# A change to a kernel

A Trainium2 kernel in Tile. Each change is traced through the code before it is run; then its result is given, and at the end why.

## The inputs

From the reference program:

~~~python
D_MODEL = 1024
BATCH = 1
SEQ = 512
DEPTH = 2
GRID_W = 64
CTX_LEN = 256
N_MIXERS = 3
EPS = 1e-6
ROPE_BASE = 10000.0
Q_BLOCK = 128
N_MOD = 6
MLA_HEADS = 8
MLA_NOPE = 128
MLA_ROPE = 64
MLA_V = 128
MLA_Q_RANK = 384
MLA_KV_RANK = 256
HG_HEADS = 8
HG_DK = D_MODEL // HG_HEADS
HG_DV = D_MODEL // HG_HEADS
HG_CHUNK = 64
DF_HEADS = 8
DF_DQK = D_MODEL // (2 * DF_HEADS)
DF_DV = 2 * DF_DQK
D_FF = -(-(8 * D_MODEL) // (3 * 256)) * 256
N_MLA = (DEPTH + N_MIXERS - 1) // N_MIXERS
N_HG = (DEPTH + N_MIXERS - 2) // N_MIXERS
N_DF = DEPTH // N_MIXERS
kernel_name = 'hybrid_mla_hgrn2_diffattn_dit'
_drawn_inputs = setup_inputs
def setup_inputs(seed: int = 0) -> dict:
    key = jax.random.key(seed)
    ks = iter(jax.random.split(key, 40))
    D = D_MODEL
    def nrm(shape, scale):
        return scale * jax.random.normal(next(ks), shape, jnp.float32)
    def gain(shape):
        return 1.0 + nrm(shape, 0.02)
    return {
        'x': nrm((BATCH, SEQ, D), 1.0),
        'c': nrm((BATCH, D), 1.0),
        'ctx': nrm((BATCH, CTX_LEN, D), 1.0),
        'c_ctx': nrm((D,), 1.0),
        'ada_w': nrm((DEPTH, D, N_MOD * D), 0.5 * D ** -0.5),
        'ada_b': nrm((DEPTH, N_MOD * D), 0.02),
        'norm1_w': gain((DEPTH, D)),
        'norm2_w': gain((DEPTH, D)),
        'ffn_w1': nrm((DEPTH, D, D_FF), D ** -0.5),
        'ffn_w3': nrm((DEPTH, D, D_FF), D ** -0.5),
        'ffn_w2': nrm((DEPTH, D_FF, D), D_FF ** -0.5),
        'mla_w_in': nrm((N_MLA, D, MLA_Q_RANK + MLA_KV_RANK + MLA_ROPE), D ** -0.5),
        'mla_q_norm_w': gain((N_MLA, MLA_Q_RANK)),
        'mla_kv_norm_w': gain((N_MLA, MLA_KV_RANK)),
        'mla_w_uq': nrm((N_MLA, MLA_Q_RANK, MLA_HEADS * (MLA_NOPE + MLA_ROPE)), MLA_Q_RANK ** -0.5),
        'mla_w_ukv': nrm((N_MLA, MLA_KV_RANK, MLA_HEADS * (MLA_NOPE + MLA_V)), MLA_KV_RANK ** -0.5),
        'mla_qn_w': gain((N_MLA, MLA_NOPE)),
        'mla_qr_w': gain((N_MLA, MLA_ROPE)),
        'mla_kn_w': gain((N_MLA, MLA_NOPE)),
        'mla_kr_w': gain((N_MLA, MLA_ROPE)),
        'mla_w_o': nrm((N_MLA, MLA_HEADS * MLA_V, D), (MLA_HEADS * MLA_V) ** -0.5),
        'hg_w_in': nrm((N_HG, D, 5 * D), D ** -0.5),
        'hg_lb_logits': nrm((DEPTH, 2, D), 1.0),
        'hg_o_norm_w': gain((N_HG, HG_DV)),
        'hg_w_o': nrm((N_HG, D, D), D ** -0.5),
        'df_w_qkv': nrm((N_DF, D, 3 * D), D ** -0.5),
        'df_qn_w': gain((N_DF, DF_DQK)),
        'df_kn_w': gain((N_DF, DF_DQK)),
        'df_lambda': nrm((N_DF, 4, DF_DQK), 0.1),
        'df_sub_norm_w': gain((N_DF, DF_DV)),
        'df_w_o': nrm((N_DF, D, D), D ** -0.5),
    }
def setup_inputs(seed=0):
    import zlib
    import numpy as np
    out = dict(_drawn_inputs(seed))
    spreads = {}
    factors = {'ctx': 3.735,
     'norm1_w': 7.12,
     'norm2_w': 6.379,
     'mla_q_norm_w': 8.0,
     'mla_kv_norm_w': 8.0,
     'mla_qn_w': 8.0,
     'mla_qr_w': 8.0,
     'mla_kn_w': 8.0,
     'mla_kr_w': 8.0,
     'hg_o_norm_w': 24.232}
    for name, (base, spread) in spreads.items():
        noise = np.random.default_rng([zlib.crc32(name.encode()), seed]).standard_normal(out[name].shape)
        drawn = base * np.exp(spread * noise) if base else spread * noise
        out[name] = jnp.asarray(drawn.astype(out[name].dtype))
    for name, factor in factors.items():
        out[name] = (out[name] * factor).astype(out[name].dtype)
    return out
~~~

## The kernel

This version passes the check below. Parts that the changes do not touch are left out, as marked.

~~~python
import math
from contextlib import ExitStack
import numpy as np
import concourse.bass as bass
import concourse.tile as tile
from concourse import mybir
from concourse.masks import make_identity
F32 = mybir.dt.float32
F32R = mybir.dt.float32r
AF = mybir.ActivationFunctionType
ALU = mybir.AluOpType
AX = mybir.AxisListType
PSUM = bass.MemoryType.PSUM
P = 128
D = 1024
KD = D // P
NL = 512
NC_ = 256
NT = NL + NC_
TT = NT // P
LT = NL // P
FF = 2816
KF = FF // P
H = 8
DN = 128
DR = 64
QR = 384
KVR = 256
EPS = 1e-6
SCALE = 1.0 / math.sqrt(DN + DR)
NEXP = "natural_log_exp_and_others"
SEGS = ((0, 0, NL), (1, NL, NT))
HALF = ((0, 0, NL // 2), (0, NL // 2, NL))
VEC_N1, VEC_N2, VEC_AB, VEC_LB, VEC_ON = 0, 16, 32, 128, 160
VEC_LEN = 161
BC_Q, BC_KV, BC_QN, BC_KN, BC_QR, BC_KR = 0, 384, 640, 768, 896, 960
BC_LEN = 1024
RING = 1024
BT = 3
ADA_HEAD = ((16,), (), (20,), (), (24,), (), (28,), (32, 36, 48, 52, 56, 60))
ADA_HG = ((), (), (), (), (), (), (), (24, 28, 32, 36))
RB = BT * 320
NB3 = BT * 384
class Kernel:
    def __init__(self, tc, a, out, dbg=None):
        self.tc, self.nc, self.a, self.out = tc, tc.nc, a, out
        self.dbg = dbg or {}
        self.ahead = {}
        self.turn = 0
    def pool(self, es, name, bufs=1, space=None, side=None):
        kw = {"reuse_waits": "tile"}
        if space is not None:
            kw["space"] = space
        if side is not None:
            kw["side"] = side
        return es.enter_context(self.tc.tile_pool(name=name, bufs=bufs, **kw))
    def weight(self, name, idx, c0, c1):
        nc = self.nc
        key = (name, idx, c0, c1)
        if key in self.ahead:
            return self.ahead.pop(key)
        src, n = self.a[name][(*idx, slice(None), slice(c0, c1))], c1 - c0
        w = self.ring.tile([P, RING], F32, tag="wf", name="wf", bufs=4)
        hi = self.ring.tile([P, RING], F32R, tag="wh", name="wh", bufs=3)
        lo = self.ring.tile([P, RING], F32R, tag="wl", name="wl", bufs=3)
        nc.sync.dma_start(out=w[:, :n], in_=src)
        nc.scalar.copy(hi[:, :n], w[:, :n])
        nc.gpsimd.tensor_sub(lo[:, :n], w[:, :n], hi[:, :n].bitcast(F32))
        return hi, lo
    def fetch(self, *key):
        self.ahead[key] = self.weight(*key)
    def mm3(self, out, terms):
        nc, n = self.nc, len(terms)
        for i, ((lh, ll), (rh, rl)) in enumerate(terms):
            nc.tensor.matmul(out, lhsT=lh, rhs=rh, start=(i == 0), stop=False)
            nc.tensor.matmul(out, lhsT=lh, rhs=rl, start=False, stop=False)
            nc.tensor.matmul(out, lhsT=ll, rhs=rh, start=False, stop=(i == n - 1))
    def mm3m(self, outs):
        nc = self.nc
        n = len(outs[0][1])
        for i in range(n):
            for out, terms in outs:
                (lh, ll), (rh, rl) = terms[i]
                nc.tensor.matmul(out, lhsT=lh, rhs=rh, start=(i == 0), stop=False)
                nc.tensor.matmul(out, lhsT=lh, rhs=rl, start=False, stop=False)
                nc.tensor.matmul(out, lhsT=ll, rhs=rh, start=False, stop=(i == n - 1))
    def build(self):
        nc, a = self.nc, self.a
        with ExitStack() as es:
            self.const = self.pool(es, "const")
            self.ring = self.pool(es, "ring")
            self.setup()
            self.layer0()
    def setup(self):
        nc, a, const = self.nc, self.a, self.const
        ident = const.tile([P, P], F32, name="ident")
        make_identity(nc, ident)
        self.ident = ident
        ones = const.tile([P, P], F32, name="ones")
        nc.vector.memset(ones, 1.0)
        self.ones = ones
        eps = const.tile([P, 1], F32, name="eps")
        nc.vector.memset(eps, EPS)
        self.eps = eps
        vec = const.tile([P, VEC_LEN], F32, name="vec")
        nc.sync.dma_start(out=vec, in_=a["VEC"])
        self.vec = vec
        cc = const.tile([P, KD, 2], F32, name="cc")
        nc.sync.dma_start(out=cc, in_=a["CC"])
        s32 = const.tile([P, KD, 32], F32, name="s32")
        nc.vector.memset(s32, 0.0)
        nc.scalar.activation(s32[:, :, 0:2], cc, AF.Silu)
        self.s32 = s32
        self.lower_bounds()
        self.mod = [const.tile([P, 48, 2], F32, name=f"mod{l}") for l in range(2)]
        self.nsc = {}
    def ada(self, l, u0, n, pool, ps, tag="ada", bufs=1):
        nc = self.nc
        rows_ps = ps.tile([P, 512], F32, tag=tag, name="rows_ps", bufs=bufs)
        for i in range(n):
            w = self.ring.tile([P, RING], F32, tag="wf", name="adaw", bufs=4)
            nc.sync.dma_start(out=w[:, :D], in_=self.a["ADA"][l, u0 + i])
            for k in range(KD):
                j = k % 4
                nc.tensor.matmul(rows_ps[32 * j:32 * j + 32, i * P:(i + 1) * P], lhsT=self.s32[:, k, :],
                                 rhs=w[:, k * P:(k + 1) * P], start=(k < 4), stop=(k >= 4))
        rows = pool.tile([P, 512], F32, tag="adarow", name="rows", bufs=1)
        nc.scalar.copy(rows[:, :n * P], rows_ps[:, :n * P])
        tp = ps.tile([P, 512], F32, tag=tag, name="ada_t", bufs=bufs)
        for i in range(n):
            nc.tensor.transpose(tp[:, i * P:(i + 1) * P], rows[:, i * P:(i + 1) * P], self.ident)
        s = pool.tile([P, 4, 2], F32, tag="adas", name="adas", bufs=2)
        nc.vector.tensor_reduce(s[:, :n], tp[:, :n * P].rearrange("p (u j c) -> p u c j", u=n, j=4)[:, :, 0:2, :], axis=AX.X, op=ALU.add)
        b = self.vec[:, VEC_AB + l * 48 + u0:VEC_AB + l * 48 + u0 + n]
        nc.vector.tensor_tensor(self.mod[l][:, u0:u0 + n, :], s[:, :n], b.unsqueeze(2).broadcast_to([P, n, 2]), op=ALU.add)
    def norm_scale(self, l, which):
        nc = self.nc
        m0 = 8 if which == 0 else 32
        t = self.const.tile([P, KD, 2], F32, name=f"nsc{l}{which}")
        v0 = (VEC_N1 if which == 0 else VEC_N2) + l * KD
        w = self.vec[:, v0:v0 + KD].unsqueeze(2).broadcast_to([P, KD, 2])
        nc.vector.scalar_tensor_tensor(t, self.mod[l][:, m0:m0 + KD, :], 1.0, w, op0=ALU.add, op1=ALU.mult)
        self.nsc[(l, which)] = t
    def sq_add(self, pool, acc, xk, s, k, c0, c1):
        nc = self.nc
        n = c1 - c0
        if k == 0:
            nc.scalar.activation(acc[:, c0:c1], xk, AF.Square)
            return
        sq = pool.tile([P, NL], F32, tag=f"sq{s}", name="sq", bufs=1)
        nc.scalar.activation(sq[:, :n], xk, AF.Square)
        eng = nc.vector if k == KD - 1 else nc.gpsimd
        eng.tensor_add(acc[:, c0:c1], acc[:, c0:c1], sq[:, :n])
    def norm_rb(self, acc, segs, pool, rb, nt):
        nc = self.nc
        rbs = []
        for i, (s, c0, c1) in enumerate(segs):
            n = c1 - c0
            t4 = n // P
            tp = nt()
            for t in range(t4):
                nc.tensor.transpose(tp[:, t * P:(t + 1) * P], acc[:, c0 + t * P:c0 + (t + 1) * P], self.ident)
            r = pool.tile([P, 3, LT], F32, tag=f"nr{i}", name="nr", bufs=1)
            nc.vector.tensor_reduce(r[:, 0, :t4], tp[:, :n].rearrange("p (t f) -> p t f", f=P), axis=AX.X, op=ALU.add)
            self.sqrt_ins = nc.scalar.activation(r[:, 1, :t4], r[:, 0, :t4], AF.Sqrt, scale=1.0 / D, bias=self.eps)
            nc.vector.reciprocal(r[:, 2, :t4], r[:, 1, :t4])
            dg = pool.tile([P, LT, P], F32, tag="dg", name="dg", bufs=1)
            nc.vector.tensor_tensor(dg[:, :t4], self.ident.unsqueeze(1).broadcast_to([P, t4, P]),
                                    r[:, 2, :t4].unsqueeze(2).broadcast_to([P, t4, P]), op=ALU.mult)
            o = rb(i, c0, c1)
            nc.tensor.matmul(o, lhsT=self.ones, rhs=dg[:, :t4].rearrange("p t f -> p (t f)"), start=True, stop=True)
            rbs.append(o)
        return rbs
    def norm(self, l, which, x, rbs, segs, pool, a_hi, a_lo):
        nc = self.nc
        sc = self.nsc[(l, which)]
        sh0 = 0 if which == 0 else 24
        for k in range(KD):
            t = pool.tile([P, NT], F32, tag="nx", name="nx", bufs=2)
            for (s, c0, c1), rb in zip(segs, rbs):
                sh = self.mod[l][:, sh0 + k, s:s + 1]
                nc.vector.scalar_tensor_tensor(t[:, c0:c1], x[s][:, k, c0 - SEGS[s][1]:c1 - SEGS[s][1]], sc[:, k, s:s + 1], rb,
                                               op0=ALU.mult, op1=ALU.mult)
                nc.scalar.activation(a_hi[:, k, c0:c1], t[:, c0:c1], AF.Identity, bias=sh)
                nc.vector.scalar_tensor_tensor(a_lo[:, k, c0:c1], t[:, c0:c1], sh, a_hi[:, k, c0:c1].bitcast(F32),
                                               op0=ALU.add, op1=ALU.subtract)
    def rsqrt(self, out, v, pool, tag):
        nc = self.nc
        sh = [P, v.shape[-1]]
        lg = pool.tile(sh, F32, tag=tag + "l", name="lg", bufs=2)
        nc.scalar.activation(lg, v, AF.Ln, bias=self.eps)
        y = pool.tile(sh, F32, tag=tag + "y", name="y", bufs=2)
        nc.scalar.activation(y, lg, AF.Exp, scale=-0.5)
        h = pool.tile(sh, F32, tag=tag + "h", name="h", bufs=2)
        nc.vector.tensor_scalar(h, v, -0.5, -0.5 * EPS, op0=ALU.mult, op1=ALU.add)
        w = pool.tile(sh, F32, tag=tag + "w", name="w", bufs=2)
        nc.vector.tensor_mul(w, h, y)
        w2 = pool.tile(sh, F32, tag=tag + "x", name="w2", bufs=2)
        nc.vector.tensor_mul(w2, w, y)
        nc.vector.scalar_tensor_tensor(out, w2, 1.5, y, op0=ALU.add, op1=ALU.mult)
    def rope(self, out, m, tab, pool):
        nc = self.nc
        n = m.shape[1]
        r1 = pool.tile([P, n, DR], F32, tag="rp1", name="rp1", bufs=1)
        nc.gpsimd.tensor_mul(r1, m, tab[:, :, 0, :])
        r2 = pool.tile([P, n, DR], F32, tag="rp2", name="rp2", bufs=1)
        v = [x.rearrange("p t (a b c) -> p t a b c", a=2, b=2) for x in (r2, m, tab[:, :, 1, :])]
        for b in range(2):
            nc.gpsimd.tensor_mul(v[0][:, :, :, b, :], v[1][:, :, :, 1 - b, :], v[2][:, :, :, b, :])
        nc.gpsimd.tensor_add(out.rearrange("p t (a c) -> p t a c", a=2), r1.unsqueeze(2).broadcast_to([P, n, 2, DR]),
                             r2.unsqueeze(2).broadcast_to([P, n, 2, DR]))
    def dump(self, name, ap):
        if name in self.dbg:
            self.nc.sync.dma_start(out=self.dbg[name], in_=ap)
    def dumpx(self, name, x):
        if name in self.dbg:
            for s, c0, c1 in SEGS:
                self.nc.sync.dma_start(out=self.dbg[name][:, :, c0:c1], in_=x[s])
    def layer0(self):
        nc, a, tc = self.nc, self.a, self.tc
        es_act = ExitStack()
        self.act = self.pool(es_act, "act")
        with ExitStack() as mla:
            a_hi = self.act.tile([P, KD, NT], F32R, tag="a_hi", name="a_hi")
            a_lo = self.act.tile([P, KD, NT], F32R, tag="a_lo", name="a_lo")
            with ExitStack() as es:
                self.mla_in(es, mla, a_hi, a_lo)
            oT = self.act.tile([P, H, NT], F32, tag="a_hi", name="oT")
# ... lines 229 to 231 left out
        if "stopo" in self.dbg:
            es_act.close()
            return
        with ExitStack() as es0:
            xp = self.pool(es0, "xp", side="right")
            self.p3 = self.pool(es0, "p3", space=PSUM)
            esc = es0.enter_context(ExitStack())
            xcp = self.pool(esc, "xcp", side="right")
            x = [xp.tile([P, KD, NL], F32, name="xl"), xcp.tile([P, KD, NC_], F32, name="xc")]
            for k in range(KD):
                for s, c0, c1 in SEGS:
                    nc.sync.dma_start(out=x[s][:, k, :], in_=a["XT"][:, k, c0:c1])
            with ExitStack() as es:
                ps = self.pool(es, "psm", space=PSUM)
                spool = self.pool(es, "n1s", side="right")
                acc = spool.tile([P, NT], F32, name="acc")
                with ExitStack() as es2:
                    self.mla_out(es2, oT, x, ps, spool, acc)
                es_act.close()
                self.dumpx("xm0", x)
                acc1 = spool.tile([P, NT], F32, name="acc1")
                with ExitStack() as es2:
                    self.ffn(es2, 0, x, SEGS, acc, ps, spool, acc1)
                self.dumpx("xf0", x)
                es_act = es0.enter_context(ExitStack())
                self.act = self.pool(es_act, "act1")
                f_hi = self.act.tile([P, KD, NT], F32R, tag="a_hi", name="f_hi")
                f_lo = self.act.tile([P, KD, NT], F32R, tag="a_lo", name="f_lo")
                self.norm_scale(1, 0)
                with ExitStack() as es2:
                    npool = self.pool(es2, "n1")
                    rbs = self.norm_rb(acc1, SEGS, npool, lambda i, c0, c1: self.bank(ps)[:, :c1 - c0], lambda: self.bank(ps))
                    self.norm(1, 0, x, rbs, SEGS, npool, f_hi, f_lo)
                    for m in (1, 2):
                        self.fetch("HW", (m, 0), 0, 1024)
                    for u in range(16, 24, 4):
                        self.ada(1, u, 4, npool, self.p3, "L", bufs=3)
            self.dump("a1", f_hi.bitcast(F32))
            esc.close()
            with ExitStack() as es:
                self.layer1(es, x, f_hi, f_lo, es_act)
    def mla_in(self, es, mla, a_hi, a_lo):
        nc, a = self.nc, self.a
        st = self.pool(es, "st", side="right")
        bc = st.tile([P, BC_LEN], F32, name="bc")
        rt = st.tile([P, TT, 2, DR], F32, name="rt")
        ktab = st.tile([P, TT, 2, DR], F32, name="ktab")
        w_hi = st.tile([P, KD, 704], F32R, name="w_hi")
        w_lo = st.tile([P, KD, 704], F32R, name="w_lo")
        ps = self.pool(es, "ps_in", bufs=3, space=PSUM)
        with ExitStack() as es1:
            ap = self.pool(es1, "adap")
            x = [ap.tile([P, KD, c1 - c0], F32, name=f"x0{s}") for s, c0, c1 in SEGS]
            for k in range(KD):
                for s, c0, c1 in SEGS:
                    nc.sync.dma_start(out=x[s][:, k, :], in_=a["XT"][:, k, c0:c1])
            for u in range(0, 16, 4):
                self.ada(0, u, 4, ap, ps, "pa", 3)
            acc = ap.tile([P, NT], F32, name="acc")
            for k in range(KD):
                for s, c0, c1 in SEGS:
                    self.sq_add(ap, acc, x[s][:, k, :], s, k, c0, c1)
            self.norm_scale(0, 0)
            rb = ps.tile([P, NT], F32, tag="tp", name="rb", bufs=1)
            rbs = self.norm_rb(acc, SEGS, ap, lambda i, c0, c1: rb[:, c0:c1], lambda: ps.tile([P, NL], F32, tag="pb", name="nt", bufs=3))
            self.norm(0, 0, x, rbs, SEGS, ap, a_hi, a_lo)
        self.dump("a_hi", a_hi.bitcast(F32))
        for k in range(KD):
            w = self.ring.tile([P, RING], F32, tag="wf", name="wf", bufs=4)
            nc.sync.dma_start(out=w[:, :704], in_=a["WIN"][:, k, :])
            nc.scalar.copy(w_hi[:, k, :], w[:, :704])
            nc.gpsimd.tensor_sub(w_lo[:, k, :], w[:, :704], w_hi[:, k, :].bitcast(F32))
        nc.sync.dma_start(out=bc, in_=a["BC"].partition_broadcast(P))
        nc.sync.dma_start(out=rt, in_=a["ROPE"])
        cn = self.pool(mla, "cn")
        cn_hi = cn.tile([P, 5, NT], F32R, name="cn_hi")
        cn_lo = cn.tile([P, 5, NT], F32R, name="cn_lo")
        kr_hh = cn.tile([P, NT], F32R, name="kr_hh")
        kr_lo = cn.tile([P, NT], F32R, name="kr_lo")
        wqk = cn.tile([P, DN], F32, name="wqk")
        qtab = cn.tile([P, TT, 2, DR], F32, name="qtab")
# ... lines 313 to 325 left out
        def proj(ts):
            pab = [(ps.tile([P, QR], F32, tag="pa", name="pa"), ps.tile([P, 320], F32, tag="pb", name="pb")) for _ in ts]
            self.mm3m([(pab[i][j], [((a_hi[:, k, t * P:(t + 1) * P], a_lo[:, k, t * P:(t + 1) * P]),
                                     (w_hi[:, k, c0:c1], w_lo[:, k, c0:c1])) for k in range(KD)])
                       for i, t in enumerate(ts) for j, (c0, c1) in enumerate(((0, QR), (QR, 704)))])
            return pab
        pabs = proj(range(3))
        for t in range(TT):
# ... lines 334 to 337 left out
            ss = tmp.tile([P, 3], F32, tag="ss", name="ss")
            junk = tmp.tile([P, QR], F32, tag="junk", name="junk")
            for i, (src, n) in enumerate(((pa, QR), (pb[:, 0:KVR], KVR), (pb[:, KVR:320], DR))):
                nc.scalar.activation(junk[:, :n], src, AF.Square, scale=1.0 / math.sqrt(n), accum_out=ss[:, i:i + 1])
            r = tmp.tile([P, 3], F32, tag="r", name="r")
            self.rsqrt(r, ss, tmp, "in")
            c = tmp.tile([P, 6, P], F32, tag="c", name="c")
# ... lines 345 to 347 left out
            m = tmp.tile([P, 1, DR], F32, tag="m", name="m")
            nc.vector.tensor_scalar(m[:, 0, :], pb[:, KVR:320], r[:, 2:3], None, op0=ALU.mult)
            self.rope(c[:, 5:6, :], m, ktab[:, t:t + 1], tmp)
            tp = ps.tile([P, 6, P], F32, tag="tp", name="tp", bufs=1)
# ... lines 352 to 359 left out
    def mla_attend(self, es, oT):
# ... lines 361 to 364 left out
        ps = self.pool(es, "ps_at", bufs=1, space=PSUM)
        arena = self.act.tile([P, 4 * RB + 2 * NB3], F32, tag="a_lo", name="arena")
        raws = arena[:, :4 * RB].rearrange("p (i t c) -> p i t c", i=4, t=BT)
        for h in range(H):
# ... lines 369 to 376 left out
            qk_hi = hp.tile([P, 3, NT], F32R, tag="qk_hi", name="qk_hi")
            qk_lo = hp.tile([P, 2, NT], F32R, tag="qk_lo", name="qk_lo")
            v_hi = hp.tile([P, TT, DN], F32R, tag="v_hi", name="v_hi", bufs=3)
            v_lo = hp.tile([P, TT, DN], F32R, tag="v_lo", name="v_lo", bufs=3)
            for t0 in range(0, TT, BT):
# ... lines 382 to 384 left out
                for t in range(t0, t0 + BT):
                    ts = slice(t * P, (t + 1) * P)
                    if even:
                        pq = ps.tile([P, 512], F32, tag="pq", name="pq", bufs=2)
                        self.mm3(pq[:, 0:384], [((cn_hi[:, k, ts], cn_lo[:, k, ts]), wq[k]) for k in range(3)])
                        nc.scalar.copy(raws[:, i % 4:i % 4 + 3:2, t - t0, 0:192], pq[:, 0:384].rearrange("p (s c) -> p s c", s=2))
                    pk = ps.tile([P, 512], F32, tag="pq", name="pk", bufs=2)
# ... lines 392 to 395 left out
                sq = tmp.tile([P, BT, 5, 64], F32, tag="sq", name="sq", bufs=1)
                nc.scalar.activation(sq.rearrange("p t g c -> p t (g c)"), raw, AF.Square, scale=1.0 / math.sqrt(DN))
                g5 = tmp.tile([P, BT, 5], F32, tag="g5", name="g5")
                nc.vector.tensor_reduce(g5, sq, axis=AX.X, op=ALU.add)
                ss = tmp.tile([P, BT, 3], F32, tag="ss", name="ss")
                nc.vector.tensor_tensor(ss[:, :, 0:3:2], g5[:, :, 0:4:3], g5[:, :, 1:5:3], op=ALU.add)
                nc.vector.tensor_scalar(ss[:, :, 1:2], g5[:, :, 2:3], 2.0, None, op0=ALU.mult)
                r = tmp.tile([P, BT, 3], F32, tag="r", name="r")
# ... lines 404 to 408 left out
                m = tmp.tile([P, BT, DR], F32, tag="m", name="m", bufs=1)
                nc.vector.tensor_tensor(m, raw[:, :, 128:192], r[:, :, 1:2].broadcast_to([P, BT, DR]), op=ALU.mult)
                self.rope(n3[:, :, 2, :], m, qtab[:, t0:t0 + BT], tmp)
                for t in range(t0, t0 + BT):
                    ts = slice(t * P, (t + 1) * P)
                    tp = ps.tile([P, 3, P], F32, tag="tp", name="tp")
# ... lines 415 to 419 left out
            for q0, nq, k0, k1 in ((0, 2, 0, TT), (2, 2, 0, TT), (4, 2, 4, TT)):
                nk = k1 - k0
                pt_hi = tmp.tile([P, TT, 256], F32R, tag="pt_hi", name="pt_hi", bufs=1)
                pt_lo = tmp.tile([P, TT, 256], F32R, tag="pt_lo", name="pt_lo", bufs=1)
                for qi in range(nq):
                    qs = slice((q0 + qi) * P, (q0 + qi + 1) * P)
                    sc = ps.tile([P, NT], F32, tag="sc", name="sc")
# ... lines 427 to 438 left out
                    nm = tmp.tile([P, 1], F32, tag="nm", name="nm")
                    nc.vector.tensor_reduce(nm, sc[:, ks], axis=AX.X, op=ALU.max, negate=True)
                    p = tmp.tile([P, NT], F32, tag="p", name="p")
                    rsum = tmp.tile([P, 1], F32, tag="rsum", name="rsum")
                    nc.scalar.activation(p[:, ks], sc[:, ks], AF.Exp, bias=nm, accum_out=rsum)
                    rinv = tmp.tile([P, 1], F32, tag="rinv", name="rinv")
                    nc.vector.reciprocal(rinv, rsum)
                    nc.vector.tensor_scalar(p[:, ks], p[:, ks], rinv, None, op0=ALU.mult)
                    tp2 = ps.tile([P, TT, P], F32, tag="tp2", name="tp2")
                    for j in range(k0, k1):
                        nc.tensor.transpose(tp2[:, j, :], p[:, j * P:(j + 1) * P], self.ident)
                    js, qq = slice(k0, k1), slice(qi * P, (qi + 1) * P)
                    nc.scalar.copy(pt_hi[:, js, qq], tp2[:, js, :])
                    nc.vector.tensor_sub(pt_lo[:, js, qq], tp2[:, js, :], pt_hi[:, js, qq].bitcast(F32))
                ov = ps.tile([P, 256], F32, tag="ov", name="ov")
                self.mm3(ov, [((v_hi[:, j, :], v_lo[:, j, :]), (pt_hi[:, j, :], pt_lo[:, j, :])) for j in range(k0, k1)])
                nc.scalar.copy(oT[:, h, q0 * P:q0 * P + 256], ov)
            if h == H - 1:
                for n in range(2):
                    self.fetch("MWO", (n,), 0, 1024)
            for u in ADA_HEAD[h]:
                self.ada(u // 48, u % 48, 4, tmp, ps, "pq", bufs=2)
    def residual(self, x, k, pos, gate, segs, pool=None, acc=None):
        nc = self.nc
        for po, (s, c0, c1) in zip(pos, segs):
            xk = x[s][:, k, c0 - SEGS[s][1]:c1 - SEGS[s][1]]
            nc.vector.scalar_tensor_tensor(xk, po, gate[:, s:s + 1], xk, op0=ALU.mult, op1=ALU.add)
            if acc is not None:
                self.sq_add(pool, acc, xk, s, k, c0, c1)
    def po(self, ps, n):
        if n == NL:
            return self.p3.tile([P, n], F32, tag="L", name="po", bufs=3)
        return self.bank(ps)[:, :n]
    def bank(self, ps):
        return ps.tile([P, 512], F32, tag="q", name="q", bufs=5)
    def proj_out(self, ps, terms, segs):
        r = []
        for s, c0, c1 in segs:
            po = self.po(ps, c1 - c0)
            self.mm3(po, [(w, (h[..., c0:c1], l[..., c0:c1])) for w, (h, l) in terms])
            r.append(po)
        return r
    def split_heads(self, oT, n, o_hi, o_lo):
        nc = self.nc
        for h in range(H):
            nc.scalar.copy(o_hi[:, h, :], oT[:, h, :])
            nc.vector.tensor_sub(o_lo[:, h, :], oT[:, h, :], o_hi[:, h, :].bitcast(F32))
    def mla_out(self, es, oT, x, ps, spool, acc):
        nc, a = self.nc, self.a
        op = self.pool(es, "op")
        o_hi = op.tile([P, H, NT], F32R, name="o_hi")
        o_lo = op.tile([P, H, NT], F32R, name="o_lo")
        self.split_heads(oT, NT, o_hi, o_lo)
        for n in range(KD):
            wh, wl = self.weight("MWO", (n,), 0, 1024)
            po = self.proj_out(ps, [((wh[:, k * P:(k + 1) * P], wl[:, k * P:(k + 1) * P]), (o_hi[:, k, :], o_lo[:, k, :]))
                                    for k in range(H)], SEGS)
            self.residual(x, n, po, self.mod[0][:, 16 + n, :], SEGS, spool, acc)
    def strassen_weights(self, raw, w, fs):
        nc = self.nc
        r0, r1 = raw
        b = lambda t, i: t[:, i * w:(i + 1) * w]
        sa = fs.tile([P, RING], F32, tag="ws", name="sa", bufs=2)
        nc.vector.tensor_add(b(sa, 1), b(r1, 0), b(r1, 1))
        nc.vector.tensor_sub(b(sa, 0), b(sa, 1), b(r0, 0))
        sb = fs.tile([P, RING], F32, tag="ws", name="sb", bufs=2)
        nc.vector.tensor_sub(b(sb, 0), b(r0, 0), b(r1, 0))
        nc.vector.tensor_sub(b(sb, 1), b(r0, 1), b(sa, 0))
        for src, c0, c1 in ((r0, 0, 2), (sa, 0, 2), (sb, 0, 2), (r1, 1, 2)):
            n = (c1 - c0) * w
            hi = self.ring.tile([P, RING], F32R, tag="wh", name="sh", bufs=3)
            lo = self.ring.tile([P, RING], F32R, tag="wl", name="sl", bufs=3)
            s = src[:, c0 * w:c1 * w]
            nc.scalar.copy(hi[:, :n], s)
            nc.gpsimd.tensor_sub(lo[:, :n], s, hi[:, :n].bitcast(F32))
            for i in range(c1 - c0):
                yield b(hi, i), b(lo, i)
    def strassen_tokens(self, op, y, T, hn):
        nc = self.nc
        b = lambda i, j: y[:, i, j * hn:(j + 1) * hn]
        nc.gpsimd.tensor_sub(T[:, 0, :], b(0, 1), b(0, 0))
        nc.gpsimd.tensor_sub(T[:, 1, :], b(1, 1), b(0, 1))
        nc.gpsimd.tensor_sub(T[:, 2, :], b(1, 1), T[:, 0, :])
        nc.gpsimd.tensor_sub(T[:, 3, :], b(1, 0), T[:, 2, :])
        for i0, i1, src in ((0, 1, b(0, 0)), (1, 3, y[:, 1, :]), (3, 7, T.rearrange("p a b -> p (a b)"))):
            hi, lo = (op[:, j, i0:i1, :].rearrange("p a b -> p (a b)") for j in range(2))
            nc.scalar.copy(hi, src)
            nc.vector.tensor_sub(lo, src, hi.bitcast(F32))
    def ffn(self, es, l, x, segs, acc, ps, spool=None, acc1=None):
        nc, a = self.nc, self.a
        n = segs[-1][2]
        hn = n // 2
        KP = KD // 2
        dram = self.pool(es, "gd", space=bass.MemoryType.DRAM)
        gd = [dram.tile([P, 2, n], F32, name=f"gd{p}") for p in range(KF // 2)]
        self.norm_scale(l, 1)
        with ExitStack() as es2:
            fs = self.pool(es2, "fs")
            fop = self.pool(es2, "fop")
            ops = [fop.tile([P, 2, 7, hn], F32R, name=f"op{j}") for j in range(KP)]
            st = lambda: fs.tile([P, 4, hn], F32, tag="s", name="s", bufs=4)
            rbs = self.norm_rb(acc, segs, fs, lambda i, c0, c1: self.bank(ps)[:, :c1 - c0], lambda: self.bank(ps))
            sc = self.nsc[(l, 1)]
            for j in range(KP):
                y = st().rearrange("p a b -> p (a b)").rearrange("p (a b) -> p a b", a=2)
                for i, k in enumerate((j, j + KP)):
                    t = fs.tile([P, n], F32, tag="nx", name="nx", bufs=1)
                    for (s, c0, c1), rb in zip(segs, rbs):
                        nc.vector.scalar_tensor_tensor(t[:, c0:c1], x[s][:, k, c0 - SEGS[s][1]:c1 - SEGS[s][1]], sc[:, k, s:s + 1], rb,
                                                       op0=ALU.mult, op1=ALU.mult)
                        nc.scalar.activation(y[:, i, c0:c1], t[:, c0:c1], AF.Identity, bias=self.mod[l][:, 24 + k, s:s + 1])
                self.strassen_tokens(ops[j], y, st(), hn)
            for u in range(40, 48, 4):
                self.ada(l, u, 4, fs, ps, "q", 5)
            for p in range(KF // 2):
                self.ffn_up(l, p, hn, ops, fs, ps, gd[p], st)
        with ExitStack() as es2:
            self.ffn_down(es2, l, x, segs, n, gd, ps, spool, acc1)
    def ffn_up(self, l, p, hn, ops, fs, ps, gd, st):
        nc = self.nc
        cs = []
        for m in ("W1", "W3"):
            raw = []
            for i in range(2):
                w = self.ring.tile([P, RING], F32, tag="wf", name="wf", bufs=4)
                nc.sync.dma_start(out=w, in_=self.a[m][l, 2 * p + i])
                raw.append(w)
            c = st()
            ws = self.strassen_weights(raw, 512, fs)
            def prod(t):
                wh, wl = next(ws)
                self.turn = (self.turn + 3) % 8
                o = (self.bank(ps) if self.turn < 5 else self.p3.tile([P, 512], F32, tag="L", name="o", bufs=3))[:, :hn]
                self.mm3(o, [((wh[:, k * P:(k + 1) * P], wl[:, k * P:(k + 1) * P]), (op[:, 0, t, :], op[:, 1, t, :]))
                             for k, op in enumerate(ops)])
                return o
            add = nc.vector.tensor_add
            nc.scalar.copy(c[:, 3, :], prod(0))
            add(c[:, 0, :], c[:, 3, :], prod(1))
            add(c[:, 1, :], c[:, 3, :], prod(5))
            p5 = prod(3)
            add(c[:, 2, :], c[:, 1, :], prod(4))
            add(c[:, 3, :], c[:, 2, :], p5)
            add(c[:, 1, :], c[:, 1, :], p5)
            add(c[:, 1, :], c[:, 1, :], prod(2))
            add(c[:, 2, :], c[:, 2, :], prod(6))
            cs.append(c.rearrange("p a b -> p (a b)"))
        s, g = cs
        nc.scalar.activation(s, s, AF.Silu)
        nc.vector.tensor_mul(g, g, s)
        nc.sync.dma_start(out=gd, in_=g.rearrange("p (a b) -> p a b", a=2))
    def ffn_down(self, es, l, x, segs, n, gd, ps, spool, acc):
        nc = self.nc
        gp = self.pool(es, "gp")
        chunks = ((0, 6), (6, 11)) if l == 0 else ((0, 11),)
        for p0, p1 in chunks:
            terms_g = []
            for p in range(p0, p1):
                g = gp.tile([P, 2, n], F32, tag="g", name="g", bufs=2)
                nc.sync.dma_start(out=g, in_=gd[p])
                gs = gp.tile([P, 2, 2, n], F32R, tag="gs", name="gs", bufs=8 if l == 0 else 11)
                nc.scalar.copy(gs[:, 0], g)
                nc.vector.tensor_sub(gs[:, 1], g, gs[:, 0].bitcast(F32))
                terms_g += [(gs[:, 0, i, :], gs[:, 1, i, :]) for i in range(2)]
            last = p1 == KF // 2
            k0, k1 = 2 * p0, 2 * p1
            step = -(-(k1 - k0) // (-(-(k1 - k0) // 8)))
            for c in range(KD):
                terms = []
                for k in range(k0, k1, step):
                    m = min(step, k1 - k)
                    wh, wl = self.weight("W2", (l, c), k * P, (k + m) * P)
                    terms += [((wh[:, i * P:(i + 1) * P], wl[:, i * P:(i + 1) * P]), terms_g[k - k0 + i]) for i in range(m)]
                po = self.proj_out(ps, terms, segs)
                self.residual(x, c, po, self.mod[l][:, 40 + c, :], segs, spool if last else None, acc if last else None)
                if last and l == 1:
                    nc.sync.dma_start(out=self.out[:, c, :], in_=x[0][:, c, :])
    def lower_bounds(self):
        nc, c = self.nc, self.const
        l0, l1 = self.vec[:, VEC_LB:VEC_LB + 16], self.vec[:, VEC_LB + 16:VEC_LB + 32]
        mx = c.tile([P, 16], F32, name="lbm")
        nc.vector.tensor_tensor(mx, l0, l1, op=ALU.max)
        e = c.tile([P, 2, 16], F32, name="lbe")
# ... lines 622 to 624 left out
        sm = c.tile([P, 16], F32, name="lbs")
        nc.vector.tensor_add(sm, e[:, 0, :], e[:, 1, :])
        nc.vector.reciprocal(sm, sm)
        self.p0 = c.tile([P, 16], F32, name="p0")
        self.p1 = c.tile([P, 16], F32, name="p1")
        nc.vector.tensor_mul(self.p0, e[:, 0, :], sm)
        nc.vector.tensor_mul(self.p1, e[:, 1, :], sm)
    def layer1(self, es, x, f_hi, f_lo, es_act):
        nc, a = self.nc, self.a
        with ExitStack() as es1:
            spool = self.pool(es1, "n3s", side="right")
            acc = spool.tile([P, NL], F32, name="acc")
            es2 = es1.enter_context(ExitStack())
            oT = self.pool(es2, "oT1", side="right").tile([P, H, NL], F32, name="o1T")
            with ExitStack() as es3:
# ... lines 640 to 642 left out
            o_hi = self.act.tile([P, H, NL], F32R, tag="a_hi", name="o_hi")
            o_lo = self.act.tile([P, H, NL], F32R, tag="a_lo", name="o_lo")
            self.split_heads(oT, NL, o_hi, o_lo)
            segs = SEGS[:1]
            for n in range(KD):
                wh, wl = self.weight("HWO", (n,), 0, 1024)
                sg = segs if n < KD - 1 else HALF
                po = self.proj_out(ps, [((wh[:, k * P:(k + 1) * P], wl[:, k * P:(k + 1) * P]), (o_hi[:, k, :], o_lo[:, k, :]))
                                        for k in range(H)], sg)
                self.residual(x, n, po, self.mod[1][:, 16 + n, :], sg, spool, acc)
            es2.close()
            es_act.close()
            with ExitStack() as es2:
                self.ffn(es2, 1, x, HALF, acc, ps)
    def hgrn(self, es, a_hi, a_lo, oT):
        nc, a = self.nc, self.a
# ... lines 659 to 661 left out
        ps = self.pool(es, "ps_h", space=PSUM)
        msk = hc.tile([P, 6, 32], F32, name="msk")
        nc.sync.dma_start(out=msk, in_=a["MSK"])
        zero = hc.tile([P, 1], F32, name="zero")
        nc.vector.memset(zero, 0.0)
        won = self.vec[:, VEC_ON:VEC_ON + 1]
        iv = None
        for h in range(H):
            pr = self.head_proj(h, a_hi, a_lo, hp, tmp, ps)
            if h % 2 == 0:
                iv = hp.tile([P, TT, 256], F32, tag="iv", name="iv", bufs=2)
                wi = [self.weight("HWI", (h // 2,), s * 1024, (s + 1) * 1024) for s in range(2)]
                for t in range(TT):
                    ts = slice(t * P, (t + 1) * P)
                    pi = self.p3.tile([P, 512], F32, tag="L", name="pi", bufs=3)[:, :256]
# ... lines 677 to 685 left out
    def hproj(self, h, m, ps, a_hi, a_lo, segs, turn=False):
        wh, wl = self.weight("HW", (m, h), 0, 1024)
        r = [self.p3.tile([P, 512], F32, tag="L", name="pz", bufs=3)[:, :c1 - c0] for c0, c1 in segs]
        outs = [(p, [((wh[:, k * P:(k + 1) * P], wl[:, k * P:(k + 1) * P]), (a_hi[:, k, c0:c1], a_lo[:, k, c0:c1])) for k in range(KD)])
                for p, (c0, c1) in zip(r, segs)]
        if turn:
            self.mm3m(outs)
        else:
            for p, terms in outs:
                self.mm3(p, terms)
        return r
    def head_proj(self, h, a_hi, a_lo, hp, tmp, ps):
        nc = self.nc
        X = hp.tile([P, 4, NL], F32, tag="X", name="X", bufs=2)
        F = hp.tile([P, 2, NL], F32, tag="F", name="F", bufs=2)
        Fc = tmp.tile([P, 2, NC_], F32, tag="Fc", name="Fc")
        Kc = tmp.tile([P, 2, NC_], F32, tag="Kc", name="Kc")
        for d, xs in ((1, 1), (0, 2)):
# ... lines 704 to 706 left out
            for z, n, f, k in ((zs[0], NL, F[:, d, :], X[:, xs, :]), (zs[1], NC_, Fc[:, d, :], Kc[:, d, :])):
                sf = tmp.tile([P, NL], F32, tag="sf", name="sf", bufs=3)
                nc.scalar.activation(sf[:, :n], z, AF.Sigmoid)
                nc.vector.tensor_scalar(f, sf[:, :n], p0, p1, op0=ALU.mult, op1=ALU.add)
                sn = tmp.tile([P, NL], F32, tag="sf", name="sn", bufs=3)
# ... lines 712 to 714 left out
        q = tmp.tile([P, NL], F32, tag="q", name="q")
# ... lines 716 to 718 left out
        k0 = tmp.tile([P, NL], F32, tag="k0", name="k0")
        nc.gpsimd.tensor_add(k0, X[:, 1, :], X[:, 2, :])
        gz, = self.hproj(h, 3, ps, a_hi, a_lo, ((0, NL),))
        sg = tmp.tile([P, NL], F32, tag="sf", name="sg", bufs=3)
        nc.scalar.activation(sg, gz, AF.Sigmoid)
        gs = hp.tile([P, NL], F32, tag="gs", name="gs", bufs=2)
        nc.vector.tensor_mul(gs, gz, sg)
        return X, F, Fc, Kc, q, k0, gs
    def head(self, h, ih, pr, oT, tmp, ps, msk, zero, won):
        nc = self.nc
        X, F, Fc, Kc, q, k0, gs = pr
        E = tmp.tile([P, 2, NC_], F32, tag="E", name="E")
# ... lines 731 to 737 left out
        so = ps.tile([P, 4, P], F32, tag="so", name="so")
# ... lines 739 to 741 left out
        S = tmp.tile([P, 2, LT, P], F32, tag="S", name="S")
        nc.scalar.copy(S[:, 1, 0, :], so[:, 1, :])
        nc.scalar.copy(S[:, 0, LT - 1, :], so[:, 0, :])
        lv = ps.tile([P, 8, LT, 32], F32, tag="lv", name="lv")
        T = F
        ps_ = X.ap[0][0]
        for l in range(6):
            L = 0 if l == 0 else 1 << (l - 1)
            if l:
                nb = NL // (2 * L)
                km = tmp.tile([P, NL], F32, tag="km", name="km", bufs=2)
# ... lines 753 to 764 left out
            if l:
                T = self.grow(X, T, L, tmp)
        at = ps.tile([P, LT, P], F32, tag="at", name="at")
        for L in (32, 64):
# ... lines 769 to 773 left out
            T = self.grow(X, T, L, tmp)
        att = tmp.tile([P, LT, P], F32, tag="att", name="att")
        lm = tmp.tile([P, 6, LT, 32], F32, tag="lm", name="lm")
        nc.vector.tensor_tensor(lm, lv[:, 0:6], msk.unsqueeze(2).broadcast_to([P, 6, LT, 32]), op=ALU.mult)
        dg = tmp.tile([P, LT, 32], F32, tag="dg", name="dg")
# ... lines 779 to 786 left out
        for d, slot, tiles in ((1, 1, (0, 1, 2)), (0, 2, (3, 2, 1))):
            kt = self.tok_major([X[:, slot, t * P:(t + 1) * P] for t in tiles], tmp, ps, "kt")
            u = ps.tile([P, 4, P], F32, tag="so", name="u")
# ... lines 790 to 794 left out
        o = ps.tile([P, LT, P], F32, tag="so", name="o")
# ... lines 796 to 800 left out
        ss = tmp.tile([P, LT], F32, tag="ss", name="ss")
        junk = tmp.tile([P, P], F32, tag="junk", name="junk")
        for t in range(LT):
            nc.scalar.activation(junk, o[:, t, :], AF.Square, scale=1.0 / math.sqrt(P), accum_out=ss[:, t:t + 1])
        rt = tmp.tile([P, LT], F32, tag="rt", name="rt")
        nc.scalar.activation(rt, ss, AF.Sqrt, bias=self.eps)
        nc.vector.reciprocal(rt, rt)
        on = tmp.tile([P, LT, P], F32, tag="att", name="on")
        nc.vector.tensor_tensor(on, o, rt.unsqueeze(2).broadcast_to([P, LT, P]), op=ALU.mult)
        tp = ps.tile([P, NL], F32, tag="tp", name="otp")
# ... lines 811 to 813 left out
    def tok_major(self, srcs, tmp, ps, tag):
        nc = self.nc
        tp = ps.tile([P, 4, P], F32, tag="tp", name="tp")
        for i, s in enumerate(srcs):
            nc.tensor.transpose(tp[:, i, :], s, self.ident)
        r = tmp.tile([P, 4, P], F32, tag=tag, name=tag)
        nc.scalar.copy(r[:, :len(srcs)], tp[:, :len(srcs)])
        return r
    def grow(self, X, T, L, tmp):
        nc = self.nc
        nb = NL // (2 * L)
        xv = X.rearrange("p s (m b r) -> p s m b r", m=nb, b=2)
        tv = T.rearrange("p s (m b) -> p s m b", b=2)
        for s, b in ((2, 1), (0, 0)):
            v = xv[:, s:s + 2, :, b, :]
            t = tv[:, :, :, 1 - b].unsqueeze(3).broadcast_to([P, 2, nb, L])
            nc.vector.tensor_tensor(v, v, t, op=ALU.mult)
        n = tmp.tile([P, 2, nb], F32, tag=f"T{2 * L}", name="T")
        nc.vector.tensor_tensor(n, tv[:, :, :, 0], tv[:, :, :, 1], op=ALU.mult)
        return n
def pack(i):
    f = {k: np.asarray(v) for k, v in i.items()}
    def cols(w, n):
        k, m = w.shape
        return np.ascontiguousarray(w.reshape(k // P, P, m // n, n).transpose(2, 1, 0, 3)).reshape(m // n, P, k // P * n)
    def vec(v):
        return v.reshape(-1, P).T
# ... lines 841 to 863 left out
    d["MSK"] = np.ascontiguousarray(np.tile(np.stack(lv, 1), (4, 1, 1)).astype(np.float32))
    row = np.repeat(np.arange(NL // 64, dtype=np.float32), 64)
    col = np.tile(np.arange(64, dtype=np.float32), NL // 64)
# ... lines 867 to 870 left out
    sgn = np.tile(np.repeat(np.array([-1.0, 1.0]), 16), 2)
# ... lines 872 to 874 left out
def kernel(**inputs):
    import concourse.bacc as bacc
    from concourse.bass_utils import run_bass_kernel_spmd
    nc = bacc.Bacc("TRN2", target_bir_lowering=False, num_devices=1)
    arrays = {f"in_{n}": v for n, v in pack(inputs).items()}
    aps = {n[3:]: nc.dram_tensor(n, v.shape, mybir.dt.from_np(v.dtype), kind="ExternalInput").ap() for n, v in arrays.items()}
    out = nc.dram_tensor("out_0_dram", (P, KD, NL), F32, kind="ExternalOutput").ap()
    with tile.TileContext(nc, schedule_with_timeline_sim=True) as tc:
        Kernel(tc, aps, out).build()
    r = run_bass_kernel_spmd(nc, [arrays], core_ids=[0])
    o = np.asarray(r.results[0]["out_0_dram"])
    return np.ascontiguousarray(o.transpose(2, 1, 0)).reshape(1, NL, D)
~~~

## The check

Each version is built for the chip and then run in the instruction-level simulator with its race detector on. The run must end, and the outputs must be finite and agree with the reference within bounds. A version can fail by a data race, a semaphore race, a deadlock, NaN or inf, wrong values, a read of memory that it has not written, or a refusal by the build. The simulator fills memory that was never written with NaN and refuses most reads of bytes that still belong to an earlier tile. Tile gives a tile its slot at its first write; tiles of one tag take their slots in the order in which the code first writes them, while other ready work may be reordered; a deadlock over slots is found when the kernel is built.

## Change 1, to the kernel above

~~~diff
--- before.py
+++ after.py
@@ -39,6 +39,7 @@
 BT = 3
 ADA_HEAD = ((16,), (), (20,), (), (24,), (), (28,), (32, 36, 48, 52, 56, 60))
 ADA_HG = ((), (), (), (), (), (), (), (24, 28, 32, 36))
+KEEP, SB, GSB = (1, 6), (3, 4), (7, 5)
 RB = BT * 320
 NB3 = BT * 384
 class Kernel:
@@ -513,48 +514,85 @@
             nc.gpsimd.tensor_sub(lo[:, :n], s, hi[:, :n].bitcast(F32))
             for i in range(c1 - c0):
                 yield b(hi, i), b(lo, i)
-    def strassen_tokens(self, op, y, T, hn):
-        nc = self.nc
-        b = lambda i, j: y[:, i, j * hn:(j + 1) * hn]
-        nc.gpsimd.tensor_sub(T[:, 0, :], b(0, 1), b(0, 0))
-        nc.gpsimd.tensor_sub(T[:, 1, :], b(1, 1), b(0, 1))
-        nc.gpsimd.tensor_sub(T[:, 2, :], b(1, 1), T[:, 0, :])
-        nc.gpsimd.tensor_sub(T[:, 3, :], b(1, 0), T[:, 2, :])
-        for i0, i1, src in ((0, 1, b(0, 0)), (1, 3, y[:, 1, :]), (3, 7, T.rearrange("p a b -> p (a b)"))):
-            hi, lo = (op[:, j, i0:i1, :].rearrange("p a b -> p (a b)") for j in range(2))
-            nc.scalar.copy(hi, src)
-            nc.vector.tensor_sub(lo, src, hi.bitcast(F32))
+    def split(self, hi, lo, src, eng):
+        self.nc.scalar.copy(hi, src)
+        eng.tensor_sub(lo, src, hi.bitcast(F32))
     def ffn(self, es, l, x, segs, acc, ps, spool=None, acc1=None):
         nc, a = self.nc, self.a
         n = segs[-1][2]
         hn = n // 2
         KP = KD // 2
+        keep = KEEP[l]
         dram = self.pool(es, "gd", space=bass.MemoryType.DRAM)
-        gd = [dram.tile([P, 2, n], F32, name=f"gd{p}") for p in range(KF // 2)]
+        gd = [dram.tile([P, 2, n], F32, name=f"gd{p}") for p in range(keep, KF // 2)]
+        kept = self.pool(es, "gk")
+        gk = [kept.tile([P, 2, 2, n], F32R, name=f"gk{p}") for p in range(keep)]
         self.norm_scale(l, 1)
         with ExitStack() as es2:
             fs = self.pool(es2, "fs")
             fop = self.pool(es2, "fop")
             ops = [fop.tile([P, 2, 7, hn], F32R, name=f"op{j}") for j in range(KP)]
-            st = lambda: fs.tile([P, 4, hn], F32, tag="s", name="s", bufs=4)
+            st = lambda: fs.tile([P, 4, hn], F32, tag="s", name="s", bufs=SB[l])
             rbs = self.norm_rb(acc, segs, fs, lambda i, c0, c1: self.bank(ps)[:, :c1 - c0], lambda: self.bank(ps))
             sc = self.nsc[(l, 1)]
+            T = []
             for j in range(KP):
-                y = st().rearrange("p a b -> p (a b)").rearrange("p (a b) -> p a b", a=2)
+                y = st()
+                y2 = y.rearrange("p a b -> p (a b)").rearrange("p (a b) -> p a b", a=2)
                 for i, k in enumerate((j, j + KP)):
-                    t = fs.tile([P, n], F32, tag="nx", name="nx", bufs=1)
+                    t = fs.tile([P, RING], F32, tag="ws", name="nx", bufs=2)
                     for (s, c0, c1), rb in zip(segs, rbs):
                         nc.vector.scalar_tensor_tensor(t[:, c0:c1], x[s][:, k, c0 - SEGS[s][1]:c1 - SEGS[s][1]], sc[:, k, s:s + 1], rb,
                                                        op0=ALU.mult, op1=ALU.mult)
-                        nc.scalar.activation(y[:, i, c0:c1], t[:, c0:c1], AF.Identity, bias=self.mod[l][:, 24 + k, s:s + 1])
-                self.strassen_tokens(ops[j], y, st(), hn)
+                        nc.scalar.activation(y2[:, i, c0:c1], t[:, c0:c1], AF.Identity, bias=self.mod[l][:, 24 + k, s:s + 1])
+                    for b in range(2):
+                        o = ops[j][:, :, (0, 3, 1, 2)[2 * i + b], :]
+                        self.split(o[:, 0], o[:, 1], y[:, 2 * i + b, :], nc.vector)
+                T.append(self.strassen_tokens(y, st()))
             for u in range(40, 48, 4):
                 self.ada(l, u, 4, fs, ps, "q", 5)
             for p in range(KF // 2):
-                self.ffn_up(l, p, hn, ops, fs, ps, gd[p], st)
+                s, g = (self.ffn_first if p == 0 else self.ffn_up)(l, p, hn, ops, fs, ps, st)
+                if p == 0:
+                    for op, t in zip(ops, T):
+                        self.split(op[:, 0, 4:7, :].rearrange("p a b -> p (a b)"), op[:, 1, 4:7, :].rearrange("p a b -> p (a b)"),
+                                   t[:, 1:4, :].rearrange("p a b -> p (a b)"), nc.vector)
+                        self.split(op[:, 0, 3, :], op[:, 1, 3, :], t[:, 0, :], nc.vector)
+                s, g = (t.rearrange("p a b -> p (a b)") for t in (s, g))
+                nc.scalar.activation(s, s, AF.Silu)
+                nc.vector.tensor_mul(g, g, s)
+                if p < keep:
+                    self.split(*(gk[p][:, i].rearrange("p a b -> p (a b)") for i in range(2)), g, nc.vector)
+                else:
+                    nc.sync.dma_start(out=gd[p - keep], in_=g.rearrange("p (a b) -> p a b", a=2))
         with ExitStack() as es2:
-            self.ffn_down(es2, l, x, segs, n, gd, ps, spool, acc1)
-    def ffn_up(self, l, p, hn, ops, fs, ps, gd, st):
+            self.ffn_down(es2, l, x, segs, n, gk, gd, ps, spool, acc1)
+    def strassen_tokens(self, y, T):
+        sub = self.nc.gpsimd.tensor_sub
+        sub(T[:, 0, :], y[:, 1, :], y[:, 0, :])
+        sub(T[:, 1, :], y[:, 3, :], y[:, 1, :])
+        sub(T[:, 2, :], y[:, 3, :], T[:, 0, :])
+        sub(T[:, 3, :], y[:, 2, :], T[:, 2, :])
+        return T
+    def up_bank(self, ps, hn):
+        self.turn = (self.turn + 3) % 8
+        return (self.bank(ps) if self.turn < 5 else self.p3.tile([P, 512], F32, tag="L", name="o", bufs=3))[:, :hn]
+    def ffn_first(self, l, p, hn, ops, fs, ps, st):
+        nc = self.nc
+        c = [st(), st()]
+        for i in range(2):
+            outs = []
+            for m in ("W1", "W3"):
+                wh, wl = self.weight(m, (l, 2 * p + i), 0, 1024)
+                for b in range(2):
+                    terms = [((wh[:, k * P:(k + 1) * P], wl[:, k * P:(k + 1) * P]), tuple(ops[j][:, q, t, :] for q in range(2)))
+                             for j in range(len(ops)) for k, t in ((j, 3 * b), (j + len(ops), 1 + b))]
+                    outs.append((self.up_bank(ps, hn), terms))
+            self.mm3m(outs)
+            for q, (o, _) in enumerate(outs):
+                nc.scalar.copy(c[q // 2][:, 2 * i + q % 2, :], o)
+        return c
+    def ffn_up(self, l, p, hn, ops, fs, ps, st):
         nc = self.nc
         cs = []
         for m in ("W1", "W3"):
@@ -567,8 +605,7 @@
             ws = self.strassen_weights(raw, 512, fs)
             def prod(t):
                 wh, wl = next(ws)
-                self.turn = (self.turn + 3) % 8
-                o = (self.bank(ps) if self.turn < 5 else self.p3.tile([P, 512], F32, tag="L", name="o", bufs=3))[:, :hn]
+                o = self.up_bank(ps, hn)
                 self.mm3(o, [((wh[:, k * P:(k + 1) * P], wl[:, k * P:(k + 1) * P]), (op[:, 0, t, :], op[:, 1, t, :]))
                              for k, op in enumerate(ops)])
                 return o
@@ -582,23 +619,23 @@
             add(c[:, 1, :], c[:, 1, :], p5)
             add(c[:, 1, :], c[:, 1, :], prod(2))
             add(c[:, 2, :], c[:, 2, :], prod(6))
-            cs.append(c.rearrange("p a b -> p (a b)"))
-        s, g = cs
-        nc.scalar.activation(s, s, AF.Silu)
-        nc.vector.tensor_mul(g, g, s)
-        nc.sync.dma_start(out=gd, in_=g.rearrange("p (a b) -> p a b", a=2))
-    def ffn_down(self, es, l, x, segs, n, gd, ps, spool, acc):
+            cs.append(c)
+        return cs
+    def ffn_down(self, es, l, x, segs, n, gk, gd, ps, spool, acc):
         nc = self.nc
         gp = self.pool(es, "gp")
         chunks = ((0, 6), (6, 11)) if l == 0 else ((0, 11),)
+        keep = len(gk)
         for p0, p1 in chunks:
             terms_g = []
             for p in range(p0, p1):
-                g = gp.tile([P, 2, n], F32, tag="g", name="g", bufs=2)
-                nc.sync.dma_start(out=g, in_=gd[p])
-                gs = gp.tile([P, 2, 2, n], F32R, tag="gs", name="gs", bufs=8 if l == 0 else 11)
-                nc.scalar.copy(gs[:, 0], g)
-                nc.vector.tensor_sub(gs[:, 1], g, gs[:, 0].bitcast(F32))
+                if p < keep:
+                    gs = gk[p]
+                else:
+                    g = gp.tile([P, 2, n], F32, tag="g", name="g", bufs=2)
+                    nc.sync.dma_start(out=g, in_=gd[p - keep])
+                    gs = gp.tile([P, 2, 2, n], F32R, tag="gs", name="gs", bufs=GSB[l])
+                    self.split(gs[:, 0], gs[:, 1], g, nc.vector)
                 terms_g += [(gs[:, 0, i, :], gs[:, 1, i, :]) for i in range(2)]
             last = p1 == KF // 2
             k0, k1 = 2 * p0, 2 * p1
~~~

### Trace

1. The hunks, in order.
- Constants: `KEEP=(1,6)`, `SB=(3,4)`, `GSB=(7,5)`, indexed by layer `l`.
- The old `strassen_tokens` goes; `split(hi, lo, src, eng)` is added (ScalarE copy, then a subtract).
- `ffn`: `gd` shrinks to `11-keep` DRAM tiles; new pool `gk` with `keep` tiles `[P,2,2,n]` F32R; tag `s` gets `bufs=SB[l]`; `t` moves from tag `nx` to tag `ws` (`[P,RING]`, 2 bufs); raw `y` blocks are split into `ops[j]` slots 0,3,1,2; the result of `strassen_tokens` is kept in list `T`; `p == 0` runs `ffn_first`, then splits every `T` into slots 4:7 and 3; silu and multiply move here.
- New `strassen_tokens(y, T)`, `up_bank` (PSUM tags `q`, `L`), `ffn_first` (two `st()` tiles, ring tags `wf/wh/wl`, four PSUM tiles per `i`).
- `ffn_up`: `prod` calls `up_bank`; returns `cs`.
- `ffn_down`: takes `gk`; tag `gs` gets `bufs=GSB[l]`.

2. Lifetime of the tiles of tag `s` before the change. Each trip `j` took `y` and a `T`, and `T` was read inside the same trip by `nc.scalar.copy(hi, src)` and `nc.vector.tensor_sub(lo, src, ...)`. Both tiles were released before the next trips needed slots. In `ffn_up` two `c` tiles lived per `p`. Four slots sufficed.

3. Lifetime after the change. Writers of `T_j`: the four GpSimd `sub` lines in `strassen_tokens`. Readers outside that function: only
`self.split(op[:, 0, 4:7, :]..., t[:, 1:4, :]..., nc.vector)` and `self.split(op[:, 0, 3, :], op[:, 1, 3, :], t[:, 0, :], nc.vector)` in the `p == 0` block. A tile is released after all its accessors, so `T_j` holds its slot until both splits have run.

4. What does the second split wait on? It writes `op[:, :, 3, :]`. That slot was first filled with `y[:, 1, :]` by `(0, 3, 1, 2)[2 * i + b]` at `i=0, b=1`. `ffn_first` reads it: `(j, 3 * b)` gives `t = 3` for `b = 1`, for every `j` in 0..3 and both `i`. The overwrite is a write after read, so it follows the `ffn_first` matmuls. In `mm3m` each output accumulates terms over all four `ops[j]`, for `i = 0` and again `i = 1`. The `i = 1` matmuls on `ops[0]` slot 3 come in program order after the `i = 0` matmuls on `ops[3]`; the Trainium skill, TensorE page, states that matmuls stay in program order. Hence the release of `T_0` needs `ops[3]` written, which needs `y_3` written.

5. Slots of tag `s`, layer 0, `SB[0] = 3`, first writes in code order `y0, T0, y1, T1, y2, T2, y3, T3, c0, c1`.
- `j=0`: `y0` slot A, `T0` slot B. `y0` is released after its four splits and the subs. Held: `T0`.
- `j=1`: `y1` slot C, `T1` slot A once `y0` is free. `y1` released. Held: `T0`, `T1`.
- `j=2`: `y2` takes C, the last free slot. `T2` needs a slot at `sub(T[:, 0, :], y[:, 1, :], y[:, 0, :])`. That instruction reads `y2`, so `y2` cannot be released first. Live: `T0`, `T1`, `y2`, three of three.
Can `T0` or `T1` be released by reordering? The split into 4:7 may run early: nothing read those slots before. The split into slot 3 may not, by step 4. Does the release of `T0` need the whole chain of step 4, or less? Even without matmul order, the `i = 1` outputs take PSUM tiles from `up_bank` while the `i = 0` tiles are freed only by copies into `c`, which need complete sums and a slot for `c`. Turns for the eight outputs give five `q` and three `L` tiles, so all eight could in principle be live. For `T1`: its slot-3 readers are term 2 of each output, after terms 0 and 1. With the engine's stream in code order all `i = 0` terms, `ops[2]` and `ops[3]` among them, come first.

6. Suppose the scheduler did interleave the `i = 1` matmuls early. That needs four weights (`W1`, `W3` for `i = 0, 1`) live at once under tags `wh` and `wl`, each `bufs=3`. A weight tile is released only after its `k = 0..7` readers, which include terms on `ops[3]`. The fourth weight (`W3`, `i = 1`) gets no slot until one of the first three has finished with `ops[3]`. Its `b = 1` matmul reads `ops[0]` slot 3, so `T0` cannot be freed before `ops[3]` exists. This holds on any ordering. The cycle: `T2` waits for a slot of `s`; the slot waits for the release of `T0` or `T1`; that waits for `ffn_first`'s last reads of slot 3; these wait for `ops[3]`; `ops[3]` waits for `y3`, first written after `T2`. The cycle closes.

7. Layer 1, `SB[1] = 4`. After `j=2`: `T0, T1, T2` held, `y3` takes the fourth slot, and `T3`'s first write reads `y3` and has no slot. Here `ops[3]` is written from `y3` by the splits, so the matmuls can start. But `c0`, `c1` are first written after `T3` and need slots too. With four weights in three slots, the fourth follows once `i = 0` matmuls finish, and eight PSUM tiles are possible only if `rbs` and `ada` have left tag `q`. Layer 1 might therefore get through; layer 0 comes first and decides.

8. Values of `ffn_first`, briefly. Terms pair weight block `k=j` with slot `3b` (`y[0]` or `y[1]`: chunk `j`, token half `b`) and block `j+4` with slot `1+b` (`y[2]`, `y[3]`: chunk `j+4`). The old code read `raw` as two halves of `w = 512`, matching. The copy goes to `c[q // 2][:, 2 * i + q % 2, :]`, filling all four blocks of both tiles. The `sub` lines match the old `b(i, j)` as `y[:, 2i+j]`. Slots 3..6 receive `T0..T3` as before. The packing of `W1` lies in lines left out.

9. Tag `ws`: `t` is `[P, RING]` like `sa`, `sb`, written on `c0:c1` before the activation reads it; sound.

10. Tag `gs`: layer 0 chunk one needs `p = 1..5`, five tiles, chunk two five, within 7. Layer 1 needs `p = 6..10`, five of 5. `gk[p]` is written by `split` for `p < keep` before `ffn_down` reads it.

11. Space, layer 0, `hn = 384`: tag `s` drops 6144 bytes, `nx` drops 3072, `gk` adds 4·768·4 = 12288, a net 3072. Layer 1: `gk` adds 6·8192 = 49152, while `ops` is 4·14336 = 57344 against 86016 in layer 0. The full total is not formed here; a refusal for space stays possible but unshown.

12. Weighing. The slot cycle of steps 5 and 6 in layer 0 is certain on every schedule: three slots cannot hold `T0`, `T1`, `y2` and `T2`. A space refusal is only possible. The forecast is a deadlock over tag `s`, reported when the kernel is built.

Verdict before the run: it deadlocks (chance of passing: 3 in 100).

### Result

The version deadlocked.

~~~text
DeadlockException: Deadlock detected!
Tile s_5561 (needed by I-5562, InstTensorTensor from kernel.py::572) is waiting for a slot of tag 's' (without tag= or offset=, a tile's tag is its name) of pool 'fs' (bufs=3); all of that tag's slots are held by s_5513, s_5537, s_5542.
Tile wh_5819 (needed by I-5822, InstTensorCopy from kernel.py::68) is waiting for a slot of tag 'wh' (without tag= or offset=, a tile's tag is its name) of pool 'ring' (bufs=3); all of that tag's slots are held by wh_5695, wh_5703, wh_5811.
Tile wf_6074 (needed by I-6075, InstDMACopy from kernel.py::602) is waiting for a slot of tag 'wf' (without tag= or offset=, a tile's tag is its name) of pool 'ring' (bufs=4); all of that tag's slots are held by wf_5818, wf_5946, wf_5948, wf_6072.
Tile sa_5951 (needed by I-5952, InstTensorTensor from kernel.py::503) is waiting for a slot of tag 'ws' of pool 'fs' (bufs=2); all of that tag's slots are held by nx_5567, nx_5576.
If the tiles on a line above must be live at the same time, raise bufs= for their tag or give some of them another tag.
  line 919, in kernel: with tile.TileContext(nc, schedule_with_timeline_sim=True) as tc:
~~~

## Trying a fix

Steps 5 and 6 found this fault: `s_5561` is `T2`, and the three slots of tag `s` are held by `T0` (`s_5513`), `T1` (`s_5537`) and `y2` (`s_5542`). `wh_5819` is the fourth weight of step 6. Only block 0 of each `T` must outlive `ffn_first`.

~~~diff
--- before.py
+++ after.py
@@ -536,5 +536,5 @@
             rbs = self.norm_rb(acc, segs, fs, lambda i, c0, c1: self.bank(ps)[:, :c1 - c0], lambda: self.bank(ps))
             sc = self.nsc[(l, 1)]
-            T = []
+            d = st()
             for j in range(KP):
                 y = st()
@@ -549,5 +549,8 @@
                         o = ops[j][:, :, (0, 3, 1, 2)[2 * i + b], :]
                         self.split(o[:, 0], o[:, 1], y[:, 2 * i + b, :], nc.vector)
-                T.append(self.strassen_tokens(y, st()))
+                t = self.strassen_tokens(y, st(), d[:, j, :])
+                op = ops[j]
+                self.split(op[:, 0, 4:7, :].rearrange("p a b -> p (a b)"), op[:, 1, 4:7, :].rearrange("p a b -> p (a b)"),
+                           t[:, 1:4, :].rearrange("p a b -> p (a b)"), nc.vector)
             for u in range(40, 48, 4):
                 self.ada(l, u, 4, fs, ps, "q", 5)
@@ -555,8 +558,6 @@
                 s, g = (self.ffn_first if p == 0 else self.ffn_up)(l, p, hn, ops, fs, ps, st)
                 if p == 0:
-                    for op, t in zip(ops, T):
-                        self.split(op[:, 0, 4:7, :].rearrange("p a b -> p (a b)"), op[:, 1, 4:7, :].rearrange("p a b -> p (a b)"),
-                                   t[:, 1:4, :].rearrange("p a b -> p (a b)"), nc.vector)
-                        self.split(op[:, 0, 3, :], op[:, 1, 3, :], t[:, 0, :], nc.vector)
+                    for j, op in enumerate(ops):
+                        self.split(op[:, 0, 3, :], op[:, 1, 3, :], d[:, j, :], nc.vector)
                 s, g = (t.rearrange("p a b -> p (a b)") for t in (s, g))
                 nc.scalar.activation(s, s, AF.Silu)
@@ -568,9 +569,9 @@
         with ExitStack() as es2:
             self.ffn_down(es2, l, x, segs, n, gk, gd, ps, spool, acc1)
-    def strassen_tokens(self, y, T):
+    def strassen_tokens(self, y, T, d):
         sub = self.nc.gpsimd.tensor_sub
-        sub(T[:, 0, :], y[:, 1, :], y[:, 0, :])
+        sub(d, y[:, 1, :], y[:, 0, :])
         sub(T[:, 1, :], y[:, 3, :], y[:, 1, :])
-        sub(T[:, 2, :], y[:, 3, :], T[:, 0, :])
+        sub(T[:, 2, :], y[:, 3, :], d)
         sub(T[:, 3, :], y[:, 2, :], T[:, 2, :])
         return T
~~~

The four deferred blocks share one tile `d`, and each `T` is split into slots 4:7 at once, so it is released within its trip. Layer 0 then holds `d`, `y` and `T`, later `d`, `c0` and `c1`: three of three. No tile or byte is added. The remaining risks are the space total, about 200 KiB by the printed tiles in layer 0, and an ordering over `wh` or PSUM that the first fault hid; both look small. Chance of passing: 88 in 100.

The patched version passed the check.

The run confirms that the slots of `s`, the weights and the PSUM tiles suffice in both layers and that the values agree; it was not run on a chip. The patch cures the fault for the check. "No tile or byte is added" is half wrong: `d` is a new tile, within the old slots. It gives up block 0 of each `T`, now unused, and in layer 0 leaves no spare slot during `ffn_first`.

## Why change 1 failed

Tiles of one tag that must be live together have to fit its `bufs`; the rule comes from the code and the message. Before the change each `T` had its last reader inside its own trip, so no trip depended on a later one for a slot. With the patch that is true again of every `T`, and only `d` crosses the trips.

On a chip. The build stops while the instructions are being ordered, so no program exists and nothing reaches a chip.

The trace in hindsight. Steps 5 and 6 decided it, by the slot count and the `wh` count. Step 4 reached a true conclusion on too weak a ground: matmuls keep the order of the engine's queue, but Tile may reorder ready work when it fills that queue, so step 6 carries the proof. Step 5 is false in "term 2 of each output": only the `b = 1` outputs read slot 3. Step 7 stands as a possibility; whether layer 1 of the failing version blocks was not run. Step 8 rested on the left-out packing of `W1`; the patched version leaves `ffn_first` as it was and agrees with the reference. The space doubt of step 11 is closed: the patched version has the same pools, tags and slots, and the build accepted it.

To carry over. When a change moves a tile's last reader out of a loop, count the tiles of its tag that are then live at each first write against `bufs`, and follow what that last reader waits on, overwrites of data still to be read included.
